# A change to a kernel

A Trainium2 kernel in raw Bass. Each change is traced through the code before it is run; then its result is given, and at the end why.

## The inputs

From the reference program:

~~~python
D_MODEL = 1024
BATCH = 1
SEQ = 128
DEPTH = 1
DEC_BATCH = 1
DEC_SEQ = 256
PAST_LEN = 128
GRID_W = 64
ATTN_HEADS = 8
KV_HEADS = 2
HEAD_DIM = 64
ATTN_WIDTH = ATTN_HEADS * HEAD_DIM
KV_WIDTH = KV_HEADS * HEAD_DIM
ROPE_THETA = 10000.0
Q_BLOCK = 128
GLA_HEADS = 4
GLA_DK = 64
GLA_DV = 128
GLA_K_WIDTH = GLA_HEADS * GLA_DK
GLA_V_WIDTH = GLA_HEADS * GLA_DV
GLA_GATE_RANK = 16
GLA_TAU = 16.0
GLA_CHUNK = 64
N_BRANCHES = 2
IN_WIDTHS = (ATTN_WIDTH, KV_WIDTH, KV_WIDTH, GLA_K_WIDTH, GLA_K_WIDTH, GLA_V_WIDTH, GLA_V_WIDTH,
             2 * GLA_GATE_RANK, N_BRANCHES * D_MODEL)
IN_TOTAL = (ATTN_WIDTH + 2 * KV_WIDTH + 2 * GLA_K_WIDTH + 2 * GLA_V_WIDTH
            + 2 * GLA_GATE_RANK + N_BRANCHES * D_MODEL)
N_GROUPS = 4
EXPERTS_PER_GROUP = 8
N_EXPERTS = N_GROUPS * EXPERTS_PER_GROUP
D_EXPERT = 256
TOP_K_INNER = 2
DEEPNORM_ALPHA = (2.0 * DEPTH) ** 0.25
DEEPNORM_BETA = (8.0 * DEPTH) ** -0.25
LN_EPS = 1e-6
RMS_EPS = 1e-6
~~~

The reference program's inputs, by name, type and shape:

~~~text
x_prompt: float32 [1, 128, 1024]
x_sample: float32 [1, 256, 1024]
cache_k: float32 [1, 1, 128, 2, 64]
cache_v: float32 [1, 1, 128, 2, 64]
state_gla_fwd: float32 [1, 1, 4, 64, 128]
state_gla_bwd: float32 [1, 1, 4, 64, 128]
c: float32 [1, 1024]
c_ctx: float32 [1024]
w_ada: float32 [1, 1024, 6144]
b_ada: float32 [1, 6144]
w_in: float32 [1, 1024, 4384]
q_norm: float32 [1, 64]
k_norm: float32 [1, 64]
gla_w_gate: float32 [1, 2, 16, 256]
gla_b_gate: float32 [1, 2, 256]
gla_norm: float32 [1, 128]
w_br_attn: float32 [1, 512, 1024]
w_br_gla: float32 [1, 512, 1024]
w_out: float32 [1, 1024, 1024]
ln1_g: float32 [1, 1024]
ln1_b: float32 [1, 1024]
router_group_w: float32 [1, 1024, 4]
router_group_b: float32 [1, 4]
router_expert_w: float32 [1, 1024, 32]
router_expert_b: float32 [1, 32]
exp_w_gate: float32 [1, 32, 1024, 256]
exp_w_up: float32 [1, 32, 1024, 256]
exp_w_down: float32 [1, 32, 256, 1024]
ln2_g: float32 [1, 1024]
ln2_b: float32 [1, 1024]
~~~

## The kernel

This version passes the check below. Parts that the changes do not touch are left out, as marked.

~~~python
import numpy as np
from contextlib import ExitStack
import concourse.bass as bass
from concourse import mybir
fp32 = mybir.dt.float32
u32 = mybir.dt.uint32
ALU = mybir.AluOpType
ACT = mybir.ActivationFunctionType
AX = mybir.AxisListType
P = 128
D = 1024
KT = D // P
N_LAT, N_CTX, N_PAST = 256, 128, 128
LAT_TILES, TILES = N_LAT // P, (N_LAT + N_CTX) // P
CTX = TILES - 1
TOKENS = TILES * P
HALF = 512
HEADS, KV, HD = 8, 2, 64
GH, DK, DV = 4, 64, 128
PAIRS = GH // 2
CHUNK = 64
# ... lines 22 to 34 left out
KVL = 2 * KV * HD + 2 * RANK
# ... lines 36 to 48 left out
def constants():
# ... lines 50 to 54 left out
    same = (s // CHUNK) == (t // CHUNK)
# ... lines 56 to 62 left out
    rows = np.arange(P)
# ... lines 64 to 94 left out
FIRST_MG = 5 * TILES
# ... lines 96 to 127 left out
AFTER[8].insert(0, ("rows", 0))
AFTER[14].append(("rows", 1))
for _j, _i in ((14, 2), (17, 0), (20, 1)):
    AFTER[_j] += [("gout2", _i)]
    AFTER[_j + 1] += [("gout3", _i)]
SIG_JOB = FIRST_MG + 12
SIG_BULK = (slice(0, 4), slice(8, 12), slice(4, 8), slice(12, 13))
# ... lines 135 to 140 stand in the diff
        self.at = dict(known or {})
        for n, job in enumerate(jobs):
            b = ring[n % len(ring)]
            self.at[job] = (banks[b], full[b], read[b], uses[b])
            uses[b] += 1
    def bank(self, *job):
        return self.at[job][0]
    def claim(self, pe, *job):
        bank, _, read, k = self.at[job]
        if k:
            pe.wait_ge(read, k)
        return bank
    def filled(self, ins, *job):
        ins.then_inc(self.at[job][1], 1)
    def wait_full(self, eng, *job):
        bank, full, _, k = self.at[job]
        eng.wait_ge(full, k + 1)
        return bank
    def was_read(self, ins, *job):
        ins.then_inc(self.at[job][2], 1)
    def wait_read(self, eng, *job):
        eng.wait_ge(self.at[job][2], self.at[job][3] + 1)
# ... lines 163 to 167 left out
    for kind, ring in zip(HALVED, ((4, 5, 6), (3, 0, 1))):
# ... lines 169 to 172 left out
    for kind, a in STEPS:
# ... lines 174 to 183 left out
        elif kind in ("lr", "z", "kT", "qT", "gT", "pT", "score", "rows"):
# ... lines 185 to 195 left out
def program(nc, T):
    ctx = ExitStack()
    with ctx:
        def sb(name, shape, dt=fp32):
            return ctx.enter_context(nc.sbuf_tensor(name, shape, dt))
        def sem(name):
            return ctx.enter_context(nc.semaphore(name))
# ... lines 203 to 225 left out
        decay = sb("decay", [P, TILES, 8])
# ... lines 227 to 234 left out
        at = [0]
        def carve(*shape):
            n = int(np.prod(shape))
            a = X[:, at[0]:at[0] + n]
            at[0] += n
            assert at[0] <= 24576
            names = [f"x{k}" for k in range(len(shape))]
            if len(shape) > 1:
                a = a.rearrange(f"p ({' '.join(names)}) -> p {' '.join(names)}",
                                **dict(zip(names[1:], shape[1:])))
            return a
        q = carve(TILES, HALF)
        kvl = carve(TILES, KVL)
        gqk = carve(TILES, 2, GH * DK)
        vg = carve(TILES, HALF)
        rg = carve(TILES, HALF)
        logg = carve(TILES, 2, GH * DK)
        E = carve(3, 2, GH * DK)
# ... lines 253 to 262 stand in the diff
        kTl = carve(N_LAT + N_PAST)
        kTc = carve(N_CTX)
        kc = carve(KV * HD)
        vc = carve(KV * HD)
        Pr = carve(4, 3 * P)
# ... lines 268 to 331 left out
        both = sb("both", [P, TILES, NE])
# ... lines 333 to 356 left out
        banks = [ctx.enter_context(nc.psum_tensor(f"bank{i}", [P, HALF], fp32)) for i in range(8)]
# ... lines 358 to 361 left out
        main = Banks((0, 1), banks, full, read, main_jobs(), uses, first.at)
        side = Banks((2, 7, 3), banks, full, read, side_jobs(), uses, first.at)
        outb = [banks[4], banks[5], banks[6]]
        gub = [banks[5], banks[2]]
        acc = [[banks[0], banks[3]], [banks[4], banks[7]], [banks[5], banks[2]]]
# ... lines 367 to 373 stand in the diff
            "settled mod_stored mod_in gate2_in slots_done round_done weights_asked weights_full "
            "w_step cleared zeros_y tok_in sel_ready alpha_ready acc_full gate_in up_in ctx_added").split()}
# ... lines 376 to 388 left out
        O = {n: sem(f"over_{n}") for n in (
# ... lines 390 to 421 left out
        def pick(src, e):
            a = src[:, e:e + 1] if isinstance(e, int) else src[:, bass.ds(e, 1)]
            names = "a b c d"[0:2 * (len(a.shape) - 2) - 1]
# ... lines 425 to 435 left out
        @block.sync
        def _(sp):
# ... lines 438 to 444 stand in the diff
                sp.dma_start(rbias[:, 0:GROUPS], T["router_group_b"].to_broadcast([P, GROUPS])).then_inc(S["params_in"], 16)
                sp.dma_start(rbias[:, GROUPS:GROUPS + NE], T["router_expert_b"].to_broadcast([P, NE]))\
# ... lines 447 to 451 left out
                for d in range(2):
                    sp.dma_start(wgate2[d * RANK:(d + 1) * RANK, d * GH * DK:(d + 1) * GH * DK], T["gla_w_gate"][0, d])\
                        .then_inc(S["small_in"], 16)
                sp.dma_start(kc, T["cache_k"][0, 0].rearrange("t k d -> t (k d)")).then_inc(S["small_in"], 16)
# ... lines 456 to 462 stand in the diff
            for i in range(TILES):
                src = T["x_sample"][0, i * P:(i + 1) * P, :] if i < LAT_TILES else T["x_prompt"][0]
# ... lines 465 to 468 left out
            def load_half(kind, g, landed):
                buf = W[:, WJ[kind, 0] % 2, :]
                ks = slice(4 * g, 4 * g + 4)
# ... lines 472 to 478 left out
            for j, (kind, n) in enumerate(WEIGHTS):
# ... lines 480 to 499 left out
                else:
                    w = buf.rearrange("p (m k n) -> p m k n", m=2, k=4)
                    cols = slice(n * HALF, (n + 1) * HALF)
                    for kv, src in enumerate(T["w_br_attn"][0].rearrange("(a k p) n -> a p k n", a=KV, p=HD)):
                        sp.dma_start(w[kv * HD:(kv + 1) * HD, 0], src[:, :, cols]).then_inc(w_in[j % 2], 16)
                    sp.dma_start(w[:, 1], T["w_br_gla"][0].rearrange("(k p) n -> p k n", p=P)[:, :, cols])\
                        .then_inc(w_in[j % 2], 16)
            sp.wait_ge(S["att_ready"], TILES)
# ... lines 508 to 526 left out
            sp.wait_ge(S["h2_ready"], TILES)
# ... lines 528 to 568 left out
                    sp.dma_start(T["o_prompt"][0][:, 0:HALF], fin(i, 0)[:, 0:HALF]).then_inc(S["out_done"], 16)
            sp.wait_ge(S["out_done"], 16 * (TILES + 1))
        @block.gpsimd
# ... lines 572 to 579 stand in the diff
            def power(n):
                asked[0] += 1
                pool.wait_ge(S["pow_asked"], asked[0])
# ... lines 583 to 586 left out
            for kind, a in STEPS:
                if kind == "kprep":
                    power(KV)
                elif kind == "qprep":
                    power(HEADS)
# ... lines 592 to 599 stand in the diff
                            .then_inc(S["at_masked"], 1)
                elif kind == "chainC" and a == 1:
                    side.wait_read(pool, "uC", 1, 0)
                    side.wait_read(pool, "uC", 1, 1)
# ... lines 604 to 610 stand in the diff
                        .then_inc(S["ctx_out"], 16)
                    pool.dma_start(T["o_v"][0, 0].rearrange("t k d -> t (k d)"), kvl[:, CTX, KV * HD:2 * KV * HD])\
                        .then_inc(S["ctx_out"], 16)
            for i in range(TILES):
                power(1)
                power(1)
                pool.wait_ge(S["h2_ready"], i + 1)
# ... lines 618 to 678 left out
            nc.gpsimd.tensor_tensor(fin(CTX, 0), fin(CTX, 0), fin(CTX, 1), ALU.add).then_inc(S["ctx_added"], 1)
# ... lines 680 to 682 left out
        def _(dve):
# ... lines 684 to 686 left out
            def step(ins):
                steps[0] += 1
                ins.then_inc(S["dve_step"], 1)
                dve.wait_ge(S["dve_step"], steps[0])
# ... lines 691 to 695 left out
            def ask_power(out, in_, scale, shift):
                powers[0] += 1
                V.tensor_scalar(out, in_, scale, shift, ALU.mult, ALU.add).then_inc(S["pow_asked"], 1)
# ... lines 699 to 764 left out
            def modulate(g):
                bank = side.wait_full(dve, "modc", g)
                mc = bank[:, 0:4 * KT].rearrange("p (k s) -> p k s", s=2)
                ks = slice(4 * g, 4 * g + 4)
                step(V.tensor_copy(modc[:, ks, :], mc[:, ks, :]))
                ks = slice(KT + 4 * g, KT + 4 * g + 4)
                ins = V.tensor_scalar_add(modc[:, ks, :], mc[:, ks, :], 1.0)
                side.was_read(ins, "modc", g)
                side.wait_read(dve, "modc", g)
                for i in range(TILES):
                    side.wait_read(dve, "xT", i, g)
                    for k in range(4 * g, 4 * g + 4):
                        ins = V.tensor_scalar(hT[:, i, k, :], hT[:, i, k, :], modc[:, KT + k, stream(i):stream(i) + 1],
                                              modc[:, k, stream(i):stream(i) + 1], ALU.mult, ALU.add)
# ... lines 779 to 783 left out
            modulate(0)
            modulation(1)
# ... lines 786 to 794 stand in the diff
                elif kind == "rows":
                    bank = side.wait_full(dve, "rows", a)
                    for r in range(4):
                        rows = slice(32 * r, 32 * r + 2)
                        ins = V.tensor_scalar_add(part[rows, 3, :], bank[rows, :], float((4 * a + 4 + r) // 2 == 4))
                    side.was_read(ins, "rows", a)
                elif kind == "kprep":
                    main.wait_read(dve, "proj", "kvl", 0, a)
# ... lines 803 to 809 left out
                elif kind == "qprep":
                    main.wait_read(dve, "proj", "q", 0, a)
# ... lines 812 to 816 left out
                    tell(V.tensor_copy(q[:, a, :].rearrange("p (j k d) -> p k j d", k=KV, d=HD),
                                       t1.rearrange("p (k j d) -> p k j d", k=KV, d=HD)), "q_ready")
                elif kind == "z":
                    bank = side.wait_full(dve, "z", a)
                    z = logg[:, a].rearrange("p d n -> p (d n)")
                    ins = V.tensor_tensor(z, bank[:, :], zbias[:, :], ALU.add)
                    side.was_read(ins, "z", a)
# ... lines 824 to 829 left out
                elif kind == "cum":
                    ex = [E[:, j] for j in range(3)]
                    side.wait_read(dve, "rest", a)
                    if a:
                        side.wait_full(dve, "kgT", a - 1)
                    qk = gqk[:, a]
                    wide = [qk[:, j, :].unsqueeze(1).to_broadcast([P, 2, GH * DK]) for j in range(2)]
                    V.scalar_tensor_tensor(qkt[:, 0], wide[0], DK ** -0.5, ex[0], ALU.mult, ALU.mult)
                    V.tensor_tensor(qkt[:, 1], wide[1], ex[1], ALU.mult)
# ... lines 839 to 850 stand in the diff
                    if lat and a == 3:
                        continue
                    if lat and a == 0:
                        dve.wait_ge(S["states_in"], 16 * 4)
                    for d in range(2):
# ... lines 856 to 871 stand in the diff
                    bank = side.wait_full(dve, "kT", a)
                    at_ = (2 if a == 3 else a) * P
                    side.was_read(V.tensor_copy(kTc if a == 2 else kTl[:, at_:at_ + P], bank[:, 0:P]), "kT", a)
                elif kind == "gout":
                    dve.wait_ge(S["gla_full"], 1 if a == 2 else 2)
                    tell(V.tensor_copy(og, outb[a][:, :]), "gla_read")
                    step(V.tensor_tensor(tg, og, og, ALU.mult))
                    step(V.tensor_reduce(ss[:, 0:GH], per_head(tg, GH), AX.X, ALU.add))
                    ask_power(ss[:, 0:GH], ss[:, 0:GH], 1.0 / DV, EPS)
                elif kind == "gout2":
                    dve.wait_ge(S["pow_done"], powers[0])
                    step(V.tensor_tensor(per_head(og, GH), per_head(og, GH),
                                         rstd[:, 0:GH].unsqueeze(2).to_broadcast([P, GH, DV]), ALU.mult))
# ... lines 885 to 895 stand in the diff
                    w = 3 * P if i < LAT_TILES else P
                    bank = side.wait_full(dve, "score", a)
                    if a >= 3:
                        side.wait_read(dve, "score", a - 3)
                    V.tensor_reduce(negmax[:, a % 3:a % 3 + 1], bank[:, 0:w], AX.X, ALU.max, negate=True)\
                        .then_inc(S["negmax_ready"], 1)
                    if a % 2 == 1:
                        for n in (a - 1, a):
                            hn = HEAD_JOBS[n][1]
                            side.wait_read(dve, "score", n)
                            step(V.reciprocal(rden[:, i, hn:hn + 1], rowsum[:, i, hn:hn + 1]))
                            V.tensor_scalar(Pr[:, n % 4, 0:w], Pr[:, n % 4, 0:w], rden[:, i, hn:hn + 1], None, ALU.mult)\
                                .then_inc(S["p_ready"], 1)
                elif kind == "pT":
# ... lines 910 to 912 left out
                    if a >= 4:
                        dve.wait_ge(S["pv_done"], a // 2 - 1)
# ... lines 915 to 918 left out
            for c in range(KT):
                dve.wait_ge(S["mg_sig"], SIG_READY[c])
# ... lines 921 to 927 left out
                tell(V.tensor_tensor(mT[:, :, c, :], by_tile[0], by_tile[1], ALU.add), "merged_ready")
            for i in range(TILES):
                for n in range(2):
                    cols = slice(n * HALF, (n + 1) * HALF)
# ... lines 932 to 940 left out
                dve.wait_ge(S["ln1_in"], 32)
# ... lines 942 to 991 left out
            def tables(r):
# ... lines 993 to 998 left out
                rows, back, ready = (gidx, sidx, S["idx_ready"]) if isinstance(r, int) else (gidxo, sidxo, O["idx_ready"])
                V.tensor_copy(rows[:, :], banks[4][:, NE:2 * NE]).then_inc(ready, 1)
                V.tensor_copy(back[:, :], banks[4][:, 0:NE]).then_inc(ready, 1)
                V.tensor_scalar(rkj, rkj, -float(SLOT_ROWS), None, ALU.add).then_inc(S["table_step"], 1)
# ... lines 1003 to 1005 left out
            def row_weights(r):
                lat, ctx = (wl, wc) if isinstance(r, int) else (wlo, wco)
# ... lines 1008 to 1011 left out
                V.tensor_tensor(lat[:, :], banks[4][:, 2 * NE:3 * NE], ctx[:, :], ALU.subtract).then_inc(S["w_step"], 1)
# ... lines 1013 to 1047 left out
            def add_pair(i):
                dve.wait_ge(fin_in[i], 32)
                V.tensor_tensor(fin(i, 0), fin(i, 0), fin(i, 1), ALU.add).then_inc(S["added"], 1)
# ... lines 1051 to 1095 left out
            for i in range(TILES):
# ... lines 1097 to 1103 left out
                for h in range(2):
                    cols = slice(h * HALF, (h + 1) * HALF)
# ... lines 1106 to 1112 left out
                for h in range(2):
                    cols = slice(h * HALF, (h + 1) * HALF)
# ... lines 1115 to 1117 left out
        def _(act):
            A_ = nc.scalar.activation
# ... lines 1120 to 1134 left out
            A_(conde[:, :, :], cond[:, :, :], ACT.Exp, scale=-1.0).then_inc(S["cond_exp"], 1)
            def x_columns(i):
                for g in range(2):
                    bank = side.wait_full(act, "xT", i, g)
                    side.was_read(A_(hT[:, i, 4 * g:4 * g + 4, :].rearrange("p k t -> p (k t)"), bank[:, :], ACT.Copy),
# ... lines 1140 to 1149 left out
            def evict_projection(j):
                kind, n, i = PROJ[j]
                bank = main.wait_full(act, "proj", kind, n, i)
# ... lines 1153 to 1159 stand in the diff
                    act.sem_inc(S["mg_sig"], 1)
            for j, (kind, n, i) in enumerate(PROJ):
                evict_projection(j)
                for what, a in AFTER[j]:
                    if what == "lr":
                        bank = side.wait_full(act, "lr", a)
                        side.was_read(A_(lrT[:, a * P:(a + 1) * P], bank[0:2 * RANK, 0:P], ACT.Copy), "lr", a)
                    elif what == "z":
                        act.wait_ge(S["z_ready"], a + 1)
                        zz = kl[:, a].rearrange("p d n -> p (d n)")
                        A_(zz, zz, ACT.Exp).then_inc(S["lexp"], 1)
                        act.wait_ge(S["lexp"], 2 * a + 1)
                        A_(zz, zz, ACT.Ln, bias=1.0).then_inc(S["lexp"], 1)
                    elif what == "cum":
                        if a:
                            act.wait_ge(S["qk_decayed"], a)
                        bank = side.wait_full(act, "cum", a)
                        flat = [E[:, j2].rearrange("p d n -> p (d n)") for j2 in range(3)]
                        A_(flat[0], bank[:, :], ACT.Exp)
                        side.was_read(A_(flat[1], bank[:, :], ACT.Exp, scale=-1.0), "cum", a)
                        bank = side.wait_full(act, "rest", a)
                        side.was_read(A_(flat[2], bank[:, :], ACT.Exp), "rest", a)
                        bank = side.wait_full(act, "decay", a)
                        side.was_read(A_(decay[:, a, :], bank[:, 0:8], ACT.Exp), "decay", a)
                    elif what == "tr":
                        bank = side.wait_full(act, "qgT", a)
                        side.was_read(A_(qgT[:, a].rearrange("p j t -> p (j t)"), bank[:, :], ACT.Copy), "qgT", a)
# ... lines 1187 to 1207 stand in the diff
                    elif what == "score":
                        ti, h = HEAD_JOBS[a]
                        w = 3 * P if ti < LAT_TILES else P
                        act.wait_ge(S["negmax_ready"], a + 1)
# ... lines 1212 to 1214 left out
                        ins = A_(Pr[:, a % 4, 0:w], bank[:, 0:w], ACT.Exp, bias=negmax[:, a % 3:a % 3 + 1],
                                 accum_out=rowsum[:, ti, h:h + 1])
                        side.was_read(ins, "score", a)
                    elif what == "aout":
                        act.wait_ge(S["pv_done"], PAIRED * ATT_ORDER[a])
                        A_(attnT[:, a].rearrange("p k t -> p (k t)"), outb[a][:, :], ACT.Copy).then_inc(S["att_ready"], 1)
                if j == SIG_JOB:
                    for m in (j - 1, j):
                        main.wait_read(act, "proj", *PROJ[m])
                    for done in SIG_BULK:
                        m = mgs[:, done, :]
                        A_(m, m, ACT.Sigmoid).then_inc(S["mg_sig"], 1)
                for what, a in AFTER[j]:
                    if what == "rows":
                        side.wait_read(act, "rows", a)
# ... lines 1230 to 1241 left out
            act.wait_ge(S["pv_done"], len(HEAD_JOBS) // 2)
            act.wait_ge(S["gated"], TILES)
# ... lines 1244 to 1257 left out
            act.wait_ge(S["merged_ready"], KT)
            for j in range(2):
                act.dma_start(ln1(j), (T["ln1_g"], T["ln1_b"])[j].to_broadcast([P, D])).then_inc(S["ln1_in"], 16)
# ... lines 1261 to 1265 left out
            act.wait_ge(S["h2_ready"], TILES)
# ... lines 1267 to 1269 left out
            A_(gtmp[:, :, :], gtmp[:, :, :], ACT.Exp).then_inc(S["exp_done"], 1)
            act.wait_ge(S["exp_asked"], 2)
            A_(rv[:, 3, :], rv[:, 3, :], ACT.Exp).then_inc(S["exp_done"], 1)
            def tokens(b, done):
                A_(xTe[:, b].rearrange("p k n -> p (k n)"), banks[0][:, :], ACT.Copy).then_inc(done, 1)
            def experts(r):
                with act.Fori(0, NE) as it:
# ... lines 1277 to 1279 left out
                    A_(xTo, banks[0][:, :], ACT.Copy).then_inc(O["xTe_ready"], 1)
                    act.wait_ge(O["gu_full"], n + 1)
                    settle(act)
                    A_(sgo, banks[5][:, 0:P], ACT.Silu).then_inc(O["silu_ready"], 1)
            act.wait_ge(S["xTe_full"], 1)
            tokens(0, S["xTe_ready"])
            for n in range(NE):
# ... lines 1287 to 1289 left out
                A_(sg, gub[n % 2][:, 0:P], ACT.Silu).then_inc(S["silu_ready"], 1)
# ... lines 1291 to 1298 left out
        def _(pe):
            mm, tp = nc.tensor.matmul, nc.tensor.transpose
# ... lines 1301 to 1306 left out
            def modulation(n):
# ... lines 1308 to 1315 left out
                for g in range(2):
# ... lines 1317 to 1322 left out
                    for j in range(4):
                        ins = mm(bank[32 * j:32 * j + 32, :], csil[:, 4 * g + j, :], wg[:, j, :], start=g == 0, stop=g == 1,
                                 skip_group_check=True)
# ... lines 1326 to 1335 left out
            def keep_busy(count):
                for _ in range(count):
                    mm(banks[6][:, :], ident, cst[:, 0:HALF], start=True, stop=True)
# ... lines 1339 to 1346 left out
            def project_half(kind, i, g):
# ... lines 1348 to 1354 left out
                cols = KVL if kind == "kvl" else HALF
# ... lines 1356 to 1358 left out
                if g:
                    main.filled(ins, "proj", kind, 0, i)
                    if i == TILES - 1:
                        main.wait_full(pe, "proj", kind, 0, i)
# ... lines 1363 to 1386 left out
            def project(kind, n, i):
# ... lines 1388 to 1393 left out
                if i == TILES - 1:
                    main.wait_full(pe, "proj", kind, n, i)
                    used(pe.nop(), kind, n)
            def project_gate(n, c):
# ... lines 1398 to 1402 left out
                if c == MGC - 1:
                    main.wait_full(pe, "proj", "mg", n, c)
                    used(pe.nop(), "mg", n)
            def intra(a):
                pe.wait_ge(S["at_masked"], 2 * a + 2)
                if a == 0:
                    main.wait_read(pe, "proj", "vg", 0, TILES - 1)
                for d in range(2):
                    for h in range(GH):
                        ins = mm(outb[a][:, h * DV:(h + 1) * DV], A[:, d, h, :], vg[:, a, h * DV:(h + 1) * DV],
                                 start=d == 0 and h == 0, stop=False, skip_group_check=True)
                ins.then_inc(S["intra_done"], 1)
            def chain(lat, a):
                St, name = (Sl, "uL") if lat else (Sc, "uC")
                where = []
                for d in range(2):
                    c = a if d == 0 else (3 if lat else 1) - a
                    where.append((c // 2, c % 2) if lat else (CTX, c))
                if lat and a == 0:
                    pe.wait_ge(S["states_in"], 64)
                if a:
                    for d in range(2):
# ... lines 1425 to 1434 stand in the diff
                    return
                for d, (tile, c) in enumerate(where):
                    bank = side.claim(pe, name, a, d)
                    for pr in range(PAIRS):
# ... lines 1439 to 1445 stand in the diff
            def four(job, src):
                bank = side.claim(pe, *job)
                for j in range(4):
                    ins = tp(bank[:, j * P:(j + 1) * P], src(j), ident)
                side.filled(ins, *job)
            gla_order = {2: 1, 0: 2, 1: 3}
            for j, (kind, n, i) in enumerate(PROJ):
# ... lines 1453 to 1458 left out
                for what, a in AFTER[j]:
                    if what == "ada":
                        modulation(a)
                    elif what == "rows":
                        bank = side.claim(pe, "rows", a)
                        for r in range(4):
                            main.wait_read(pe, "ada", 4 * a + 4 + r)
                            ins = mm(bank[32 * r:32 * r + 2, :], const("selcol"), part[:, r, :], start=True, stop=True,
                                     skip_group_check=True)
                        side.filled(ins, "rows", a)
                    elif what == "lr":
                        if a == 0:
                            pe.wait_ge(S["small_in"], 16 * 5)
                        main.wait_read(pe, "proj", "kvl", 0, a)
                        bank = side.claim(pe, "lr", a)
                        side.filled(tp(bank[0:2 * RANK, 0:P], kvl[:, a, 2 * KV * HD:KVL], ident), "lr", a)
                    elif what == "z":
                        side.wait_read(pe, "lr", a)
                        bank = side.claim(pe, "z", a)
# ... lines 1478 to 1483 stand in the diff
                            for d, x_ in enumerate("fb"):
                                ins = mm(bank[:, d * GH * DK:(d + 1) * GH * DK], const(f"{m}_{x_}"), logg[:, a, d, :],
                                         start=True, stop=True)
                            side.filled(ins, job, a)
                        bank = side.claim(pe, "decay", a)
                        for d in range(2):
                            for pr in range(PAIRS):
                                c = 4 * d + 2 * pr
                                ins = mm(bank[:, c:c + 2], logg[:, a, d, pr * P:(pr + 1) * P], const("chunks"),
                                         start=True, stop=True)
                        side.filled(ins, "decay", a)
                    elif what == "tr":
                        pe.wait_ge(S["qk_decayed"], a + 1)
                        for job, m in (("qgT", 0), ("kgT", 1)):
                            four((job, a), lambda jj: qkt[:, m, jj // 2, (jj % 2) * P:(jj % 2 + 1) * P])
# ... lines 1499 to 1511 stand in the diff
                        chain(what == "chainL", a)
                    elif what == "kT":
                        if a < TILES:
                            pe.wait_ge(S["kprepped"], a + 1)
                        bank = side.claim(pe, "kT", a)
                        side.filled(tp(bank[:, 0:P], kvl[:, a, 0:KV * HD] if a < TILES else kc, ident), "kT", a)
                    elif what == "qT":
                        pe.wait_ge(S["q_ready"], a + 1)
                        four(("qT", a), lambda jj: q[:, a, jj * P:(jj + 1) * P])
                    elif what == "gT":
                        pe.wait_ge(S["gated"], gla_order[a])
                        four(("gT", a), lambda jj: rg[:, a, jj * P:(jj + 1) * P])
                    elif what == "score":
# ... lines 1525 to 1529 left out
                        bank = side.claim(pe, "score", a)
# ... lines 1531 to 1534 left out
                    elif what == "pT":
                        ti, h = HEAD_JOBS[a]
                        pe.wait_ge(S["p_ready"], a + 1)
# ... lines 1538 to 1541 left out
                    elif what == "pv":
# ... lines 1543 to 1548 left out
                        for c, v in enumerate(vals):
                            for kv in range(KV):
                                rows = slice(kv * HD, (kv + 1) * HD)
# ... lines 1552 to 1554 left out
                        ins.then_inc(S["pv_done"], 1)
            for c in range(KT):
                w = weights("br", c // 4).rearrange("p (m k n) -> p m k n", m=2, k=4)
                if c == 0:
                    pe.wait_ge(S["att_ready"], TILES)
# ... lines 1560 to 1570 left out
            for i in range(TILES):
                for n in range(2):
# ... lines 1573 to 1575 left out
                    for k in range(KT):
                        pe.wait_ge(S["merged_ready"], k + 1)
                        ins = mm(bank[:, :], mT[:, i, k, :], w[:, k, :], start=k == 0, stop=k == KT - 1)
                    main.filled(ins, "wo", n, i)
            def second_transposes(i):
                pe.wait_ge(S["h2_ready"], i + 1)
# ... lines 1582 to 1600 left out
            for i in range(1, TILES):
                ins = mm(bank[:, i * NE:TILES * NE], const("ones"), flat[:, 0:(TILES - i) * NE], start=False, stop=True,
                         skip_group_check=True)
# ... lines 1604 to 1621 left out
            def weight_table():
                for j in range(TOPK * TILES):
                    ins = mm(banks[4][:, 2 * NE:3 * NE], Rk[j], idrw[:, j], start=j == 0, stop=j == TOPK * TILES - 1,
                             skip_group_check=True)
# ... lines 1626 to 1631 left out
            def last_gate_up(bank, x_, w, done):
                wg, wu = ebuf[w][0]
                for landed, a, b, wx in ((S["gate_in"], 0, P, wg), (S["up_in"], P, 2 * P, wu)):
                    pe.wait_ge(landed, 16)
                    for k in range(KT):
                        h, c = k // 4, k % 4
                        for hh in range(2):
                            ins = mm(bank[hh * 64:hh * 64 + 64, a:b], x_[:, c, h * 64:h * 64 + 64],
                                     wx[:, k, hh::2], start=k == 0 and a == 0, stop=k == KT - 1,
                                     skip_group_check=True)
                ins.then_inc(done, 1)
            def gate_up(bank, x_, w, done):
                wg, wu = ebuf[w][0]
                for k in range(KT):
# ... lines 1646 to 1651 left out
                    for a, b, rhs in parts:
                        for hh in range(2):
                            ins = mm(bank[hh * 64:hh * 64 + 64, a:b], x_[:, c, h * 64:h * 64 + 64],
                                     rhs(hh), start=k == 0 and a == 0, stop=k == KT - 1,
                                     skip_group_check=True)
                ins.then_inc(done, 1)
            def down(wd, done, hT_=None):
                hT_ = hidT if hT_ is None else hT_
                for hh in range(2):
                    for o in range(2):
                        ins = mm(banks[6][o * 64:o * 64 + 64, :], hT_[:, hh * 64:hh * 64 + 64],
                                 wd[hh][:, o * HALF:(o + 1) * HALF], start=hh == 0, stop=hh == 1,
                                 skip_group_check=True)
# ... lines 1665 to 1689 left out
            def residual(i, h):
                mm(acc[i][h][:, :], alphaI, x1(i)[:, h * HALF:(h + 1) * HALF], start=True, stop=False,
                   skip_group_check=True)
# ... lines 1693 to 1760 left out
            for i in range(TILES):
# ... lines 1762 to 1770 left out
                for h in range(2):
                    mm(acc[i][h][:, :], ident, fin(i, 0)[:, h * HALF:(h + 1) * HALF], start=False, stop=False,
                       skip_group_check=True)
# ... lines 1774 to 1791 left out
    for n, shape in _OUTS:
# ... lines 1793 to 1796 left out
~~~

## The check

Each version is built for the chip and then run in the instruction-level simulator with its race detector on. The run must end, and the outputs must be finite and agree with the reference within bounds. A version can fail by a data race, a semaphore race, a deadlock, NaN or inf, wrong values, a read of memory that it has not written, or a refusal by the build. The simulator fills memory that was never written with NaN and refuses most reads of bytes that still belong to an earlier tile.

## Change 1, to the kernel above

~~~diff
--- before.py
+++ after.py
@@ -135,6 +135,7 @@
 SIG_READY = [2] * 4 + [4, 5, 6, 7]
 STEPS = [x for j in range(len(PROJ)) for x in AFTER[j]]
 FILL_START = 6
+FILL_CUM = (1, 0, 0)
 FILL_NORM, FILL_ROUTER, FILL_RANK, FILL_GATHER = 4, 5, 2, 4
 class Banks:
     def __init__(self, ring, banks, full, read, jobs, uses, known=None):
@@ -253,10 +254,10 @@
         qkt = carve(2, 2, GH * DK)
         kl = carve(TILES, 2, GH * DK)
         qgT = carve(TILES, 4, P)
-        kgz = carve(4, 2, P)
+        kg = carve(2, 4, P)
         A = carve(2, GH, P)
-        Sl = carve(2, PAIRS, 2 * DV)
-        Sc = carve(2, PAIRS, 2 * DV)
+        Sl = carve(2, PAIRS, DV)
+        Sc = carve(2, PAIRS, DV)
         og = carve(HALF)
         tg = carve(HALF)
         qT = carve(TILES, 4, P)
@@ -367,7 +368,7 @@
         S = {n: sem(n) for n in (
             "consts_in cond_in params_in states_in zeros_set cond_exp cond_silu x_normed pow_asked "
             "pow_done dve_step small_in kprepped qk_decayed at_masked intra_done gla_full gla_read "
-            "negmax_ready q_ready pv_done gout_exp att_ready p_ready gated merged_ready mg_sig ln1_in h2_ready "
+            "negmax_ready q_ready pv_done att_ready p_ready gated merged_ready mg_sig ln1_in h2_ready "
             "h2_stored exp_asked exp_done ln2_in both_ready rank_ready zeros_g lexp logg_ready "
             "onehot_ready tables_full idx_ready xTe_full xTe_ready gu_full silu_ready hid_ready hT_full "
             "hT_ready y_full y_ready moe_done ctx_out out_ready out_done table_step z_ready added "
@@ -438,7 +439,7 @@
             sp.dma_start(cst[:, :], T["consts"][:, 0:NCONST]).then_inc(S["consts_in"], 16)
             def small_loads():
                 sp.wait_ge(S["zeros_set"], 5)
-                sp.wait_ge(S["zeros_g"], 5)
+                sp.wait_ge(S["zeros_g"], 2)
                 for dst, src in ((qnorm, T["q_norm"]), (knorm, T["k_norm"]), (gnorm, T["gla_norm"]),
                                  (zbias, T["gla_b_gate"].rearrange("a j n -> a (j n)"))):
                     sp.dma_start(dst[:, :], src.to_broadcast([P, dst.shape[1]])).then_inc(S["params_in"], 16)
@@ -456,7 +457,7 @@
                 sp.dma_start(vc, T["cache_v"][0, 0].rearrange("t k d -> t (k d)")).then_inc(S["small_in"], 16)
                 for d, src in enumerate((T["state_gla_fwd"], T["state_gla_bwd"])):
                     for hh in range(2):
-                        sp.dma_start(Sl[hh * DK:(hh + 1) * DK, d, :, hh * DV:(hh + 1) * DV],
+                        sp.dma_start(Sl[hh * DK:(hh + 1) * DK, d],
                                       src[0, 0].rearrange("(a b) d e -> b d a e", b=2)[hh]).then_inc(S["states_in"], 16)
             wi = T["w_in"][0].rearrange("(k p) n -> p k n", p=P)
             wa = T["w_ada"][0].rearrange("(p k) n -> p k n", k=KT)
@@ -572,8 +573,7 @@
         def _(pool):
             for a in (csil[:, :, :], abias[:, :, :], og, tg, wgate2[0:2 * RANK, :]):
                 nc.gpsimd.memset(a, 0.0).then_inc(S["zeros_set"], 1)
-            for a in (Sl, Sc, kgz, A):
-                nc.gpsimd.memset(a, 0.0).then_inc(S["zeros_g"], 1)
+            nc.gpsimd.memset(A, 0.0).then_inc(S["zeros_g"], 1)
             nc.gpsimd.memset(zu[:, :], 0).then_inc(S["zeros_g"], 1)
             pool.wait_ge(S["consts_in"], 16)
             asked = [0]
@@ -592,8 +592,9 @@
                 elif kind == "gout":
                     power(GH)
                 elif kind == "at":
+                    for hh in range(2):
+                        side.wait_read(pool, "at", a, hh)
                     for d in range(2):
-                        side.wait_read(pool, "at", a, d)
                         sgn = 1 if d == 0 else -1
                         nc.gpsimd.affine_select(out=A[:, d], in_=A[:, d], compare_op=ALU.is_ge, fill=0.0, base=0,
                                                 pattern=[[0, GH], [sgn, P]], channel_multiplier=-sgn)\
@@ -604,7 +605,7 @@
                     for d, o in ((0, T["o_sf"]), (1, T["o_sb"])):
                         for hh in range(2):
                             pool.dma_start(o[0, 0].rearrange("(a b) d e -> b d a e", b=2)[hh],
-                                           Sc[hh * DK:(hh + 1) * DK, d, :, hh * DV:(hh + 1) * DV])\
+                                           Sc[hh * DK:(hh + 1) * DK, d])\
                                 .then_inc(S["ctx_out"], 16)
                     pool.wait_ge(S["kprepped"], TILES)
                     pool.dma_start(T["o_k"][0, 0].rearrange("t k d -> t (k d)"), kvl[:, CTX, 0:KV * HD])\
@@ -786,9 +787,6 @@
             modulation(3)
             modulate(1)
             dve.wait_ge(S["params_in"], 16 * 7)
-            def block_rows(hh):
-                return slice(hh * DK, (hh + 1) * DK)
-            gla_order = {2: 0, 0: 1, 1: 2}
             for kind, a in STEPS:
                 if kind == "ada":
                     modulation(a)
@@ -839,12 +837,9 @@
                     tell(V.tensor_tensor(kl[:, a], wide[1], ex[2], ALU.mult), "qk_decayed")
                 elif kind == "tr":
                     bank = side.wait_full(dve, "kgT", a)
-                    if a:
-                        side.wait_full(dve, "at", a - 1, 1)
-                    b4 = bank[:, :].rearrange("p (j t) -> p j t", j=4)
-                    for hh in range(2):
-                        ins = V.tensor_copy(kgz[block_rows(hh), :, hh, :], b4[block_rows(hh)])
-                    side.was_read(ins, "kgT", a)
+                    if a >= 2:
+                        side.wait_full(dve, "at", a - 2, 1)
+                    side.was_read(V.tensor_copy(kg[:, a % 2].rearrange("p j t -> p (j t)"), bank[:, :]), "kgT", a)
                 elif kind in ("chainL", "chainC"):
                     lat = kind == "chainL"
                     St = Sl if lat else Sc
@@ -856,16 +851,13 @@
                         c = a if d == 0 else (3 if lat else 1) - a
                         tile, cc = (c // 2, c % 2) if lat else (CTX, c)
                         bank = side.wait_full(dve, "uL" if lat else "uC", a, d)
-                        for pr in range(PAIRS):
-                            for hh in range(2):
-                                rows, cols = block_rows(hh), slice(hh * DV, (hh + 1) * DV)
-                                u = bank[rows, pr * 2 * DV + hh * DV:pr * 2 * DV + (hh + 1) * DV]
-                                st = St[rows, d, pr, cols]
-                                if not lat and a == 0:
-                                    ins = V.tensor_copy(st, u)
-                                else:
-                                    dc = decay[rows, tile, d * 4 + pr * 2 + cc:d * 4 + pr * 2 + cc + 1]
-                                    ins = V.scalar_tensor_tensor(st, st, dc, u, ALU.mult, ALU.add)
+                        if not lat and a == 0:
+                            ins = V.tensor_copy(St[:, d].rearrange("p r e -> p (r e)"), bank[:, 0:PAIRS * DV])
+                        else:
+                            for pr in range(PAIRS):
+                                dc = decay[:, tile, d * 4 + pr * 2 + cc:d * 4 + pr * 2 + cc + 1]
+                                ins = V.scalar_tensor_tensor(St[:, d, pr, :], St[:, d, pr, :], dc,
+                                                             bank[:, pr * DV:(pr + 1) * DV], ALU.mult, ALU.add)
                         side.was_read(ins, "uL" if lat else "uC", a, d)
                         side.wait_read(dve, "uL" if lat else "uC", a, d)
                 elif kind == "kT":
@@ -885,11 +877,7 @@
                     step(V.tensor_tensor(per_head(og, GH), per_head(og, GH),
                                          gnorm[:, :].unsqueeze(1).to_broadcast([P, GH, DV]), ALU.mult))
                 elif kind == "gout3":
-                    dve.wait_ge(S["gout_exp"], gla_order[a] + 1)
-                    ex = E[:, a].rearrange("p d n -> p (d n)")
-                    step(V.tensor_scalar_add(ex, ex, 1.0))
-                    step(V.reciprocal(ex, ex))
-                    step(V.tensor_tensor(og, og, ex, ALU.mult))
+                    main.wait_read(dve, "proj", "rg", 0, a)
                     tell(V.tensor_tensor(rg[:, a, :], rg[:, a, :], og, ALU.mult), "gated")
                 elif kind == "score":
                     i, h = HEAD_JOBS[a]
@@ -1153,7 +1141,8 @@
                 dst = {"kvl": lambda: kvl[:, i, :], "gqk": lambda: gqk[:, i].rearrange("p a b -> p (a b)"),
                        "vg": lambda: vg[:, i, :], "q": lambda: q[:, i, :], "rg": lambda: rg[:, i, :],
                        "mg": lambda: mgs[:, MGC * n + i, :]}[kind]()
-                ins = A_(dst, bank[:, 0:dst.shape[1]], ACT.Sigmoid if j > SIG_JOB else ACT.Copy)
+                how = ACT.Silu if kind == "rg" else ACT.Sigmoid if j > SIG_JOB else ACT.Copy
+                ins = A_(dst, bank[:, 0:dst.shape[1]], how)
                 main.was_read(ins, "proj", kind, n, i)
                 if j > SIG_JOB:
                     main.wait_read(act, "proj", kind, n, i)
@@ -1187,21 +1176,16 @@
                     elif what == "at":
                         if a:
                             act.wait_ge(S["intra_done"], a)
-                        for d in range(2):
-                            bank = side.wait_full(act, "at", a, d)
-                            b4 = bank[:, :].rearrange("p (h t) -> p h t", h=GH)
+                        for hh in range(2):
+                            bank = side.wait_full(act, "at", a, hh)
+                            b4 = bank[:, :].rearrange("p (d r t) -> p d r t", d=2, r=PAIRS)
                             for c in range(2):
                                 rows = slice(c * CHUNK, (c + 1) * CHUNK)
-                                ins = A_(A[rows, d, :, rows], b4[rows, :, rows], ACT.Copy)
-                            side.was_read(ins, "at", a, d)
+                                ins = A_(A[rows, :, hh::2, rows], b4[rows, :, :, rows], ACT.Copy)
+                            side.was_read(ins, "at", a, hh)
                     elif what == "qT":
                         bank = side.wait_full(act, "qT", a)
                         side.was_read(A_(qT[:, a].rearrange("p j t -> p (j t)"), bank[:, :], ACT.Copy), "qT", a)
-                    elif what == "gout":
-                        main.wait_read(act, "proj", "rg", 0, a)
-                        act.wait_ge(S["qk_decayed"], TILES)
-                        A_(E[:, a].rearrange("p d n -> p (d n)"), rg[:, a, :], ACT.Exp, scale=-1.0)\
-                            .then_inc(S["gout_exp"], 1)
                     elif what == "gT":
                         bank = side.wait_full(act, "gT", a)
                         side.was_read(A_(glaT[:, a].rearrange("p k t -> p (k t)"), bank[:, :], ACT.Copy), "gT", a)
@@ -1425,10 +1409,13 @@
                         side.wait_read(pe, name, a - 1, d)
                 if lat or a:
                     for d, (tile, c) in enumerate(where):
-                        for pr in range(PAIRS):
-                            rows = slice(c * CHUNK, (c + 1) * CHUNK)
-                            ins = mm(outb[tile][rows, pr * 2 * DV:(pr + 1) * 2 * DV], qgT[:, tile, 2 * d + pr, rows],
-                                     St[:, d, pr, :], start=False, stop=False, skip_group_check=True)
+                        rows = slice(c * CHUNK, (c + 1) * CHUNK)
+                        for hh in range(2):
+                            heads = slice(hh * DK, (hh + 1) * DK)
+                            for pr in range(PAIRS):
+                                h = 2 * pr + hh
+                                ins = mm(outb[tile][rows, h * DV:(h + 1) * DV], qgT[heads, tile, 2 * d + pr, rows],
+                                         St[heads, d, pr, :], start=False, stop=False, skip_group_check=True)
                     if (lat and a == 3) or not lat:
                         ins.then_inc(S["gla_full"], 1)
                 if lat and a == 3:
@@ -1439,7 +1426,7 @@
                         rows = slice(c * CHUNK, (c + 1) * CHUNK)
                         for hh in range(2):
                             h = 2 * pr + hh
-                            ins = mm(bank[hh * DK:(hh + 1) * DK, h * DV:(h + 1) * DV],
+                            ins = mm(bank[hh * DK:(hh + 1) * DK, pr * DV:(pr + 1) * DV],
                                      kl[rows, tile, d, h * DK:(h + 1) * DK], vg[rows, tile, h * DV:(h + 1) * DV],
                                      start=True, stop=True, skip_group_check=True)
                     side.filled(ins, name, a, d)
@@ -1478,6 +1465,7 @@
                         side.filled(mm(bank[:, :], lrT[:, a * P:(a + 1) * P], wgate2[0:2 * RANK, :], start=True, stop=True),
                                     "z", a)
                     elif what == "cum":
+                        keep_busy(FILL_CUM[a])
                         pe.wait_ge(S["logg_ready"], a + 1)
                         for job, m in (("cum", "incl"), ("rest", "excl")):
                             bank = side.claim(pe, job, a)
@@ -1499,13 +1487,14 @@
                     elif what == "at":
                         side.wait_read(pe, "qgT", a)
                         side.wait_read(pe, "kgT", a)
-                        for d in range(2):
-                            bank = side.claim(pe, "at", a, d)
-                            for h in range(GH):
-                                jj = 2 * d + h // 2
-                                ins = mm(bank[:, h * P:(h + 1) * P], kgz[:, jj, h % 2, :], qgT[:, a, jj, :],
+                        two = [side.claim(pe, "at", a, hh) for hh in range(2)]
+                        for jj in range(2 * PAIRS):
+                            for hh in range(2):
+                                rows = slice(hh * DK, (hh + 1) * DK)
+                                ins = mm(two[hh][:, jj * P:(jj + 1) * P], kg[rows, a % 2, jj, :], qgT[rows, a, jj, :],
                                          start=True, stop=True)
-                            side.filled(ins, "at", a, d)
+                                if jj == 2 * PAIRS - 1:
+                                    side.filled(ins, "at", a, hh)
                     elif what == "intra":
                         intra(a)
                     elif what in ("chainL", "chainC"):
~~~

### Trace

1. The hunks in order:
- `FILL_CUM = (1, 0, 0)`.
- `kgz` becomes `kg = carve(2, 4, P)`; `Sl` and `Sc` become `carve(2, PAIRS, DV)`.
- `gout_exp` is dropped.
- The `zeros_g` wait goes from 5 to 2.
- The state DMAs into `Sl` lose their column slice.
- The Pool memsets that raise `zeros_g` keep only `A` and `zu`.
- Pool `at` waits for both banks first.
- The `Sc` output DMAs lose their column slice.
- DVE `tr` makes one copy into `kg[:, a % 2]`.
- The DVE chain works on 128 partitions.
- `gout3` reads a gated `rg`; ACT uses Silu for `rg`.
- ACT `at` evicts by `hh`, and ACT `gout` is removed.
- PE inter matmuls use K=64 slices; PE `u` columns become `pr*DV`.
- PE `cum` adds `keep_busy`.
- PE `at` uses two banks, one per `hh`.

2. Space. `kgz` took 4*2*128 = 1024 floats and `kg` takes 2*4*128 = 1024. `Sl` and `Sc` fall from 1024 to 512 each. The carve shrinks.

3. Does the `zeros_g` count still meet its wait? `memset(A)` gives 1 and `memset(zu)` gives 2, so `wait_ge(S["zeros_g"], 2)` is met after both. No other wait on `zeros_g` is printed.

4. Who writes `Sl` and `Sc` in full, now that no memset does? Four DMAs write `Sl[hh*64:(hh+1)*64, d]`, each [64, 2, 128] from a source of `b d a e` indexed by `hh`. They cover 128 partitions and both `d`. PE waits `states_in` 64, and so does DVE. For `Sc`, chain trip a=0 runs `V.tensor_copy(St[:, d]..., bank[:, 0:PAIRS * DV])` for both `d`, and PE reads `Sc` only at a=1 after `side.wait_read(pe, name, a - 1, d)`. Nothing is read unwritten.

5. The `u` bank. Matmuls write `bank[hh*64:+64, pr*128:+128]` with hh, pr in 0..1, which fills columns 0:256 on all partitions. Each is a complete start/stop group. By the Trainium skill's PSUM page a start clears bits, not data, so the earlier columns keep their values. Both read the token rows of one `c`, hence one row tile per bank. DVE then reads `bank[:, pr*DV:(pr+1)*DV]`, with `decay[:, tile, d*4+pr*2+cc]` per partition. The head is 2*pr+hh and the partition half is hh, as in the old code. The values agree. The last `ins` carries `was_read`, and the `wait_read` behind it closes the read-after-write on `St`.

6. `kg` reuse. At a=0 slot 0 is written, at a=1 slot 1, at a=2 slot 0 again. The last wait is `side.wait_full(dve, "at", 0, 1)`. PE issues jj=3 hh=0 and then jj=3 hh=1, and the latter carries that increment. Matmuls complete in program order by the skill's TensorE page, so all eight reads of slot 0 are over. The slot is safe.

7. PE `at`. `two` claims both banks first. Adjacent jobs in the ring (2, 7, 3) get different banks, and neither claim waits for its own pair; `side_jobs` itself is left out, but the keys (a, 0) and (a, 1) are unchanged. Row tile 0 goes only to `two[0]` and row tile 64 only to `two[1]`. Column block jj = 2d+pr, and ACT reads `(d r t)` with d=2, r=2. It writes `A[rows, :, hh::2, rows]`, heads hh and hh+2, shape [64, 2, 2, 64] on both sides. Pool now waits for both banks before masking either `d`, needed because each bank holds both directions. `intra_done` still guards `A` for the next tile.

8. Does the gating still order its read of `rg`? ACT writes Silu of the bank to `rg[:, i, :]` and increments by `was_read`. DVE has `main.wait_read(dve, "proj", "rg", 0, a)` before the final multiply. z * 1/(1+exp(-z)) is Silu, so the value is kept. The removed `qk_decayed` wait guarded only the reuse of `E`, which is gone as well. `og` comes out of the stepped operations of `gout2`.

9. `keep_busy(1)` at cum 0 writes all of `banks[6]`. `outb[2]` is that bank. `intra(2)` later starts with `start=d == 0 and h == 0`, after `at_masked` reaches 6, which depends on later cum steps, so no GLA sum is destroyed. The halved ring (4, 5, 6) used it earlier. Main claims of banks 0 and 1 follow later ACT evictions, but the exact AFTER position is left out. No fault can be read from the printed lines.

10. The inter matmuls. Old: K=128 against a zero-padded `St`. New: `qgT[heads, tile, 2*d+pr, rows]` and `St[heads, d, pr, :]` with heads 0:64 and then 64:128, output `outb[tile][rows, h*DV:(h+1)*DV]`. First lat trip, d=0: tile 0, c=0, output partitions 0:64 of bank 4. hh=0 writes columns 0:128 and 256:384 from row tile 0; hh=1 writes 128:256 and 384:512 from row tile 64. Operand start partitions match, and the accumulation bits were set by `intra`, so the sums would be right if executed serially.

11. Does anything separate the two row tiles? Between pr=1, hh=0 and pr=0, hh=1 there is no wait, and all target bank 4, quadrants 0 and 1. The skill's PSUM page says different row tiles may not access one PSUM bank at once, that software must synchronise them, and that in one bank and quadrant 4 or more fp32 columns raise a collision. Here there are 128 columns. In-order completion does not help, because tiles in distinct row groups overlap within about 4 ns. The middle trip a=1 (tile 0, c=1; tile 1, c=0) and the last a=3 (tile 1, c=1; tile 0, c=0) repeat it, and so does ctx a=1 in bank 6. The `at` step gave each row tile its own bank; this loop does not.

12. Weighing. Coverage of `Sl`, reuse of `kg`, layout of `A`, Silu and the semaphore counts all close. The one open place is the pair of row tiles into one bank and quadrant, present on every chain trip that reads a state. Whether the detector treats two TensorE writes as such a conflict is the uncertainty; if it holds to queue order, the version passes. The forecast is a PSUM bank conflict, at moderate confidence.

Verdict before the run: it fails with a data race (chance of passing: 47 in 100).

### Result

The version failed with a data race.

~~~text
PsumBankConflict: PSUM bank conflict (core 0): PE WRITE(bank4) and the earlier PE WRITE(bank4) both use PSUM bank 4, partitions 0-31, and nothing orders them: the earlier instruction is PE instruction #345 and engine PE is only synchronized with PE instructions through #327. PSUM collision: two Tensor Engine matmuls from different row tiles (stationary operands at SBUF partitions 0 and 64, tiling mode 64x64) write the same PSUM bank quadrant (partitions 0-63 and 0-63) without ordering. The PE array runs different row tiles of one tiling mode concurrently; on trn2 this is NRT error 1004 (PSUM_COLLISION) at 4 or more fp32 columns per matmul and silently wrong sums at 1-2 columns.
Prior Instruction I-3246 :  PE Matmult out=[dt.float32@bank4_set+256:[[512, 64], [1, 128]]] in=[dt.float32@X_set+16352:[[24576, 64], [1, 128]], dt.float32@X_set+12768:[[24576, 64], [1, 64]]] start_tensor_calc=False stop_tensor_calc=False tile_size=(64, 64) tile_position=(0, 0) 
Current Instruction I-3247 :  PE Matmult out=[dt.float32@bank4_set+128:[[512, 64], [1, 128]]] in=[dt.float32@X_set+1589088:[[24576, 64], [1, 128]], dt.float32@X_set+1585504:[[24576, 64], [1, 64]]] start_tensor_calc=False stop_tensor_calc=False tile_size=(64, 64) tile_position=(64, 0) 
~~~

## Trying a fix

Step 11 found this fault. I-3246 is pr=1, hh=0 at SBUF partition 0 and column 256 of bank4; I-3247 is pr=0, hh=1 at partition 64 and column 128. The repair tried here makes PE wait for the completed first half before hh=1.

~~~diff
--- before.py
+++ after.py
@@ -369,5 +369,5 @@
             "consts_in cond_in params_in states_in zeros_set cond_exp cond_silu x_normed pow_asked "
             "pow_done dve_step small_in kprepped qk_decayed at_masked intra_done gla_full gla_read "
-            "negmax_ready q_ready pv_done att_ready p_ready gated merged_ready mg_sig ln1_in h2_ready "
+            "negmax_ready q_ready pv_done inter_half att_ready p_ready gated merged_ready mg_sig ln1_in h2_ready "
             "h2_stored exp_asked exp_done ln2_in both_ready rank_ready zeros_g lexp logg_ready "
             "onehot_ready tables_full idx_ready xTe_full xTe_ready gu_full silu_ready hid_ready hT_full "
@@ -1397,4 +1397,5 @@
                                  start=d == 0 and h == 0, stop=False, skip_group_check=True)
                 ins.then_inc(S["intra_done"], 1)
+            halves = [0]
             def chain(lat, a):
                 St, name = (Sl, "uL") if lat else (Sc, "uC")
@@ -1409,12 +1410,16 @@
                         side.wait_read(pe, name, a - 1, d)
                 if lat or a:
-                    for d, (tile, c) in enumerate(where):
-                        rows = slice(c * CHUNK, (c + 1) * CHUNK)
-                        for hh in range(2):
-                            heads = slice(hh * DK, (hh + 1) * DK)
+                    halves[0] += 1
+                    for hh in range(2):
+                        heads = slice(hh * DK, (hh + 1) * DK)
+                        for d, (tile, c) in enumerate(where):
+                            rows = slice(c * CHUNK, (c + 1) * CHUNK)
                             for pr in range(PAIRS):
                                 h = 2 * pr + hh
                                 ins = mm(outb[tile][rows, h * DV:(h + 1) * DV], qgT[heads, tile, 2 * d + pr, rows],
                                          St[heads, d, pr, :], start=False, stop=False, skip_group_check=True)
+                        if hh == 0:
+                            ins.then_inc(S["inter_half"], 1)
+                            pe.wait_ge(S["inter_half"], halves[0])
                     if (lat and a == 3) or not lat:
                         ins.then_inc(S["gla_full"], 1)
~~~

All hh=0 matmuls of both directions finish before hh=1 starts, so no bank sees two row tiles at once within a trip; the next trip waits for the reads of u. The counter rises once in each of five trips, and gla_full stays on the last matmul. The new semaphore replaces the dropped gout_exp in number. The remaining risk is a later fault that the stop hid, such as the two-bank at step or the mask, which looks small. Chance of passing: 87 in 100.

The patched version passed the check.

The run confirms the cause within the simulator, since the patched version was not run on a chip. The patch cures the fault: `hh=1` starts only after the `hh=0` matmuls of both directions have completed, and the K=64 slices and compact states stay. It gives up the overlap of the two row tiles, also where `d=0` and `d=1` write different banks. The loop order was not tested apart from the wait.

## Why change 1 failed

The deciding rule is in the message: different row tiles of one tiling mode may not write one bank quadrant unordered, even at disjoint columns.

Before the change, `St` was zero-padded and `qgT[:, ...]` used all 128 partitions, so these matmuls had no second row tile.

A chip can meet this fault: the message names error 1004 at 4 or more fp32 columns per matmul, and each of these matmuls writes 128. This kernel was not run on a chip.

The trace in hindsight. Steps 10 and 11 decided it. The trips that step 11 lists recount correctly: a=1 gives (tile 0, c=1) and (tile 1, c=0); a=3 gives (tile 1, c=1) and (tile 0, c=0). It leaves out the lat trip a=2, (tile 1, c=0) and (tile 0, c=1), which has the same conflict; the patched loop covers it too.

The result settles the doubt of step 12: the checker does not accept PE queue order between different row tiles of one tiling mode that write one bank quadrant.

The patched version keeps the `at` loop with one bank per row tile, the two-slot `kg` and the column layout of `u`. Its pass supports steps 5 to 7 in the simulator. Step 9, on `keep_busy` into `banks[6]`, and the ring order in step 7 rested partly on left-out lines.

To carry over. When matmuls of one tiling mode take their operands from different row tiles, as the K=64 slices at partitions 0 and 64 of a split K=128 matmul do, check that different row tiles never write the same PSUM bank quadrant without ordering, even at disjoint columns.
